# A change to a kernel

A Trainium2 kernel in Tile. Each change is traced through the code before it is run; then its result is given, and at the end why.

## The inputs

From the reference program:

~~~python
D_MODEL = 1024
BATCH = 1
SEQ = 256
DEPTH = 2
PLE_DIM = 256
N_EVEN = (DEPTH + 1) // 2
N_ODD = DEPTH // 2
DA_HEADS = 4
DA_HEAD_DIM = 64
DA_V_DIM = 2 * DA_HEAD_DIM
DA_QK_WIDTH = DA_HEADS * 2 * DA_HEAD_DIM
DA_WIDTH = DA_HEADS * DA_V_DIM
ROPE_THETA = 500000.0
ROT_DIM = DA_HEAD_DIM // 4
Q_BLOCK = 128
SC_WIDTH = 512
SC_WIDTH_CONV = 3
EVEN_IN_WIDTH = 3 * DA_QK_WIDTH // 2 * 2 // 2 * 0 + DA_QK_WIDTH * 2 + DA_WIDTH + 3 * SC_WIDTH
GM_WIDTH = D_MODEL
GM_GROUPS = 8
GM_GROUP_CH = GM_WIDTH // GM_GROUPS
GM_CHUNK = 128
D_FF = 2816
N_EXPERTS = 8
TOP_K = 2
MOE_BLOCK = 256
RMS_EPS = 1e-6
LN_EPS = 1e-5
kernel_name = "hybrid_diffattn_shortconv_gmlp_moe_ple"
_drawn_inputs = setup_inputs
def setup_inputs(seed: int = 0) -> dict:
    key = jax.random.key(seed)
    ks = list(jax.random.split(key, 40))
    cnt = [0]
    def nk():
        cnt[0] += 1
        return ks[cnt[0] - 1]
    def nrm(shape, scale):
        return scale * jax.random.normal(nk(), shape, jnp.float32)
    def gain(shape):
        return 1.0 + nrm(shape, 0.05)
    x = nrm((BATCH, SEQ, D_MODEL), 1.0)
    p = nrm((DEPTH, BATCH, SEQ, PLE_DIM), 1.0)
    positions = (jax.random.randint(nk(), (BATCH, 1), 0, 1024, jnp.int32)
                 + jnp.arange(SEQ, dtype=jnp.int32)[None, :])
    dsc = D_MODEL ** -0.5
    return {
        "x": x,
        "p": p,
        "positions": positions,
        "ln_mix": gain((DEPTH, D_MODEL)),
        "ln_ffn": gain((DEPTH, D_MODEL)),
        "ln_ple": gain((DEPTH, D_MODEL)),
        "a_w_in": nrm((N_EVEN, D_MODEL, EVEN_IN_WIDTH), dsc),
        "a_lambda": nrm((N_EVEN, 4, DA_HEAD_DIM), 0.1),
        "a_subln": gain((N_EVEN, DA_V_DIM)),
        "a_conv_w": nrm((N_EVEN, SC_WIDTH, SC_WIDTH_CONV), SC_WIDTH_CONV ** -0.5),
        "a_w_out": nrm((N_EVEN, DA_WIDTH + SC_WIDTH, D_MODEL), (DA_WIDTH + SC_WIDTH) ** -0.5),
        "ffn_w1": nrm((N_EVEN, D_MODEL, D_FF), dsc),
        "ffn_w3": nrm((N_EVEN, D_MODEL, D_FF), dsc),
        "ffn_w2": nrm((N_EVEN, D_FF, D_MODEL), D_FF ** -0.5),
        "c_w_in": nrm((N_ODD, D_MODEL, 2 * GM_WIDTH), dsc),
        "c_ln_g": gain((N_ODD, GM_WIDTH)),
        "c_ln_b": nrm((N_ODD, GM_WIDTH), 0.02),
        "c_w_s": nrm((N_ODD, GM_GROUPS, GM_CHUNK, GM_CHUNK), GM_CHUNK ** -0.5),
        "c_b_s": 1.0 + nrm((N_ODD, GM_GROUPS, GM_CHUNK), 0.1),
        "c_w_out": nrm((N_ODD, GM_WIDTH, D_MODEL), GM_WIDTH ** -0.5),
        "router_w": nrm((N_ODD, D_MODEL, N_EXPERTS), dsc),
        "moe_w1": nrm((N_ODD, N_EXPERTS, D_MODEL, D_FF), dsc),
        "moe_w3": nrm((N_ODD, N_EXPERTS, D_MODEL, D_FF), dsc),
        "moe_w2": nrm((N_ODD, N_EXPERTS, D_FF, D_MODEL), D_FF ** -0.5),
        "ple_gate": nrm((DEPTH, D_MODEL, D_MODEL), dsc),
        "ple_proj": nrm((DEPTH, PLE_DIM, D_MODEL), PLE_DIM ** -0.5),
        "final_norm": gain((D_MODEL,)),
    }
def setup_inputs(seed=0):
    import zlib
    import numpy as np
    out = dict(_drawn_inputs(seed))
    spreads = {}
    factors = {'ln_ple': 3.459, 'c_ln_b': 4.948, 'c_ln_g': 3.056}
    for name, (base, spread) in spreads.items():
        noise = np.random.default_rng([zlib.crc32(name.encode()), seed]).standard_normal(out[name].shape)
        drawn = base * np.exp(spread * noise) if base else spread * noise
        out[name] = jnp.asarray(drawn.astype(out[name].dtype))
    for name, factor in factors.items():
        out[name] = (out[name] * factor).astype(out[name].dtype)
    return out
~~~

## The kernel

This version passes the check below. Parts that the changes do not touch are left out, as marked.

~~~python
import math
from contextlib import ExitStack
import numpy as np
import concourse.bass as bass
import concourse.tile as tile
from concourse import mybir
# ... lines 7 to 12 stand in the diff
ALU = mybir.AluOpType
AX = mybir.AxisListType
PSUM = bass.MemoryType.PSUM
P = 128
D = 1024
F = 2816
NE = 8
CAP = 128
SLICES = [384] * 6 + [256] * 2
SOFF = [sum(SLICES[:i]) for i in range(len(SLICES))]
# ... lines 23 to 40 stand in the diff
        off = 0
        for n in lens:
            self.chunks.append((i, off, n))
            off += n
    def rows(self, units):
        total = sum(u[3] for u in units)
        room = total % RAWC or RAWC
        i = 0
        while i < len(units):
            j, n = i, 0
            while j < len(units) and n < room:
                n += units[j][3]
                j += 1
            assert n == room
            parts, off, a = [], 0, i
            while a < j:
                b = a + 1
                while b < j and units[b][0] is units[a][0] and units[b][2:] == units[a][2:] \
                        and units[b][1] == units[b - 1][1] + 1:
                    b += 1
                w, k, c0, n1 = units[a]
                src = w[k * P:(k + b - a) * P, c0:c0 + n1].rearrange("(k p) f -> p k f", p=P)
                parts.append((off, n1, b - a, src))
                off += n1 * (b - a)
                a = b
            r = room % CVC or CVC
            self.add(parts, [r] + [CVC] * ((room - r) // CVC))
            i, room = j, RAWC
    def slab(self, w, s):
        n = SLICES[s]
# ... lines 71 to 91 stand in the diff
        self.n_conv += 1
        if self.n_conv == len(self.chunks) or self.chunks[self.n_conv][0] != ti:
            self.loaded.pop(0)
# ... lines 95 to 101 stand in the diff
        hi, lo, m = self.cur
        o = self.pos
        self.pos += n
        assert self.pos <= m
        return hi[:, o:o + n], lo[:, o:o + n]
@with_exitstack
def decoder_trunk(ctx: ExitStack, tc: tile.TileContext, x, p, positions, ln_mix, ln_ffn, ln_ple, a_w_in,
                  a_lambda, a_subln, a_conv_w, a_w_out, ffn_w1, ffn_w3, ffn_w2, c_w_in, c_ln_g, c_ln_b,
                  c_w_s, c_b_s, c_w_out, router_w, moe_w1, moe_w3, moe_w2, ple_gate, ple_proj, final_norm,
                  out, stop=None):
# ... lines 112 to 125 stand in the diff
            ring = fixed[name]
# ... lines 127 to 151 stand in the diff
    pp1, pg1 = ple_proj[1], ple_gate[1]
    st.rows([(pp0, k, 0, 1024) for k in range(2)])
    for s in range(NSL):
        st.slab(ffn_w1[0], s)
        st.slab(ffn_w3[0], s)
    w2f = ffn_w2[0]
    st.rows([(w2f, k, 0, 1024) for k in range(22)])
    st.rows([(pg0, k, 0, 1024) for k in range(8)])
    for c in (1024, 0):
        st.rows([(ci, k, c, 1024) for k in range(8)])
    st.rows([(co, k, 0, 1024) for k in range(8)])
    def w2rows(w, s):
        return [(w, SOFF[s] // P + j, 0, 1024) for j in range(SLICES[s] // P)]
    steps = [(e, s) for e in range(NE) for s in range(NSL)]
# ... lines 166 to 195 stand in the diff
    G.iota(iota, pattern=[[1, P]], base=0, channel_multiplier=0, allow_small_or_imprecise_dtypes=True)
    ident = cst.tile([P, P], F32, name="ident")
# ... lines 198 to 221 stand in the diff
        def lo(self, k, tb=None):
# ... lines 223 to 232 stand in the diff
            for j in range(4):
                c = (q * 4 + j) * P
                T.transpose(b[:, j * P:(j + 1) * P], src[:, c:c + P], ident)
            bv = b.rearrange("p (a c) -> p a c", a=4)
            hi = tr.h[q][:, :, tb * P:(tb + 1) * P]
            S.activation(hi, bv, AF.Copy)
            V.tensor_sub(tr.l[q][:, :, tb * P:(tb + 1) * P], bv, hi.bitcast(F32))
    def norm_T(g, name, keep=False):
        tr, kept = Tr(name), []
        for tb in range(2):
            hn = t4(name="hn")
# ... lines 244 to 247 left out
    def mm3(o, ah, al, bh, bl, first, last, **kw):
        T.matmul(o, ah, bh, start=first, stop=False, **kw)
        T.matmul(o, ah, bl, start=False, stop=False, **kw)
        T.matmul(o, al, bh, start=False, stop=last, **kw)
    def lin_tok(tr, ks, banks, first=0, last=0, done=None, hook=None):
# ... lines 253 to 256 left out
        for gi, grp in enumerate(groups):
            ws = [st.take(512) for _ in grp]
# ... lines 259 to 281 left out
        for tb in range(2):
# ... lines 283 to 293 left out
    V.tensor_scalar(kk, kk, MAGIC, None, op0=ALU.subtract)
# ... lines 295 to 297 left out
    for c in (c1, c2, c3):
        V.scalar_tensor_tensor(ang, kk, -c, ang, op0=ALU.mult, op1=ALU.add)
    V.tensor_scalar(ang, ang, 3.1415925, -3.1415925, op0=ALU.min, op1=ALU.max)
    sin = cst.tile([P, 2, 8], F32, name="sin")
    cos = cst.tile([P, 2, 8], F32, name="cos")
    S.activation(sin, ang, AF.Sin)
    S.activation(cos, ang, AF.Sin, scale=0.5)
    V.tensor_mul(cos, cos, cos)
    V.tensor_scalar(cos, cos, -2.0, 1.0, op0=ALU.mult, op1=ALU.add)
    lam = cst.tile([P, 1], F32, name="lam")
    ls = cst.tile([P, 2], F32, name="ls")
    junk = t4(name="junk")
    for i in range(2):
        V.scalar_tensor_tensor(junk[:, :64], lam_in[:, i * 128:i * 128 + 64], 1.0,
                               lam_in[:, i * 128 + 64:i * 128 + 128], op0=ALU.mult, op1=ALU.mult,
# ... lines 313 to 331 stand in the diff
            cb = cos[:, tb:tb + 1, :].to_broadcast([P, 16, 8])
            sb = sin[:, tb:tb + 1, :].to_broadcast([P, 16, 8])
            r = t4((P, 4, 16, 8), name="rope")
            t1, t2 = t[:, :, 0:8], t[:, :, 8:16]
            V.tensor_mul(r[:, 0], t1, cb)
# ... lines 337 to 341 left out
            yield
            for hf, dst in ((0, qT), (1, kT)):
                b = bank("qkT")
                for j in range(4):
                    c = hf * 512 + j * P
# ... lines 347 to 403 stand in the diff
        bv = b.rearrange("p (a c) -> p a c", a=4)
        hi = cat.h[0][:, :, qb * P:(qb + 1) * P]
# ... lines 406 to 440 stand in the diff
            V.tensor_scalar(cv[:, j], cg[:, j], cw[:, j, 2:3], None, op0=ALU.mult)
            V.scalar_tensor_tensor(cv[:, j, 1:], cg[:, j, :255], cw[:, j, 1:2], cv[:, j, 1:],
                                   op0=ALU.mult, op1=ALU.add)
            V.scalar_tensor_tensor(cv[:, j, 2:], cg[:, j, :254], cw[:, j, 0:1], cv[:, j, 2:],
                                   op0=ALU.mult, op1=ALU.add)
    def conv_out(i, b):
# ... lines 447 to 474 stand in the diff
            for j in range(2):
                T.transpose(b[:, j * 256 + tb * P:j * 256 + (tb + 1) * P], pt[:, tb, j * P:(j + 1) * P], ident)
        bv = b.rearrange("p (a c) -> p a c", a=2)
        S.activation(pT[0], bv, AF.Copy)
        V.tensor_sub(pT[1], bv, pT[0].bitcast(F32))
        bk = [[bank("pp") for _ in range(2)] for _ in range(2)]
        for k in range(2):
            for hf in range(2):
                wh, wl = st.take(512)
# ... lines 484 to 497 stand in the diff
                sl = slice(hf * 512, (hf + 1) * 512)
                S.activation(gt[:, sl], bk[tb][hf], AF.Sigmoid)
                V.tensor_mul(gt[:, sl], gt[:, sl], pps[tb][:, sl])
                V.tensor_add(h[:, tb, sl], h[:, tb, sl], gt[:, sl])
        lin_tok(hT, range(8), bk, 4, 6, done)
# ... lines 503 to 512 stand in the diff
        for bks in (ab, b3):
            for k in range(8):
                wh, wl = st.take(SLICES[s])
                feat_piece(hT, k, wh, wl, nb, bks, 0, k == 0, k == 7)
        gt = t4((P, 4, 256), name="sil")
        for i in range(len(ab)):
            n = min(2, nb - 2 * i)
            f0 = SOFF[s] // P + 2 * i
            sl = gt[:, 2 * i:2 * i + n].rearrange("p a c -> p (a c)")
            S.activation(sl, ab[i][:, :n * 256], AF.Silu)
            V.tensor_mul(sl, b3[i][:, :n * 256], sl)
            for j in range(n):
# ... lines 525 to 531 stand in the diff
    ple(g_ple0, pps)
# ... lines 533 to 567 stand in the diff
        vn.append(t)
    lin_tok(hT, range(8), bk, 4, 6, vdone)
    ub = [bank("up") for _ in range(4)]
    for k in range(8):
# ... lines 572 to 578 stand in the diff
    for i in range(4):
        b = bank("sgp")
        for j in range(2):
            gi = 2 * i + j
            for tb in range(2):
                T.matmul(b[:, j * 256 + tb * P:j * 256 + (tb + 1) * P], vn[tb][:, gi * P:(gi + 1) * P],
                         wsT[:, gi], start=j == 0 and tb == 0, stop=True, skip_group_check=True)
        tmp = t4((P, 2, 2, P), name="sgt")
        V.tensor_add(tmp, b.rearrange("p (a t c) -> p a t c", a=2, t=2),
                     bs[:, 2 * i:2 * i + 2][:, :, None, :].to_broadcast([P, 2, 2, P]))
        tv = tmp.rearrange("p a t c -> p a (t c)")
        V.tensor_mul(tv, tv, uT[i // 2][:, (i % 2) * 2:(i % 2) * 2 + 2])
        hi = sg.h[i // 2][:, (i % 2) * 2:(i % 2) * 2 + 2]
# ... lines 592 to 601 stand in the diff
    rank = cst.tile([P, 2, NE], F32, name="rank")
    for tb in range(2):
        t = t4(name="hnk")
        rms(tb, g_ffn1, t)
        hn.append(t)
        tT = t4((P, 8, P), name="hnT")
        for q in range(2):
            b = bank("tp")
            for j in range(4):
                c = (q * 4 + j) * P
                T.transpose(b[:, j * P:(j + 1) * P], t[:, c:c + P], ident)
            S.activation(tT[:, q * 4:q * 4 + 4].rearrange("p a c -> p (a c)"), b, AF.Copy)
        b = bank("lg")
        for k in range(8):
            T.matmul(b[:, :NE], tT[:, k], rw[:, k], start=k == 0, stop=k == 7)
        lg = sm(NE, name="lg")
        V.tensor_copy(lg, b[:, :NE])
# ... lines 619 to 636 left out
        V.scalar_tensor_tensor(Gt[:, tb], oh[:, NE:], g0[:, 1:2], Gt[:, tb], op0=ALU.mult, op1=ALU.add)
    b = bank("rk")
    T.matmul(b[:, 0:NE], before, A[:, 0], start=True, stop=True, skip_group_check=True)
    T.matmul(b[:, NE:2 * NE], before, A[:, 1], start=False, stop=False, skip_group_check=True)
    T.matmul(b[:, NE:2 * NE], ones, A[:, 0], start=False, stop=True, skip_group_check=True)
    T.matmul(b[:, 2 * NE:3 * NE], ones, A[:, 0], start=False, stop=False, skip_group_check=True)
    T.matmul(b[:, 2 * NE:3 * NE], ones, A[:, 1], start=False, stop=True, skip_group_check=True)
    V.tensor_scalar(rank, A, -1e4, 1e4, op0=ALU.mult, op1=ALU.add)
    V.tensor_add(rank.rearrange("p t e -> p (t e)"), b[:, 0:2 * NE], rank.rearrange("p t e -> p (t e)"))
    cnt = cst.tile([P, NE + 1], F32, name="cnt")
    V.tensor_copy(cnt[:, :NE], b[:, 2 * NE:3 * NE])
    V.reduce_max(cnt[:, NE:NE + 1], cnt[:, :NE], axis=AX.X)
    cnt_i = cst.tile([P, NE + 1], I32, name="cnt_i")
    V.tensor_copy(cnt_i, cnt)
    rank2 = cst.tile([P, 2, NE], F32, name="rank2")
    V.tensor_scalar(rank2, rank, -float(CAP), None, op0=ALU.add)
    def prep(e, rk):
# ... lines 654 to 660 stand in the diff
                k = q * 4 + j
                for tb in range(2):
                    T.matmul(b[:, j * P:(j + 1) * P], hn[tb][:, k * P:(k + 1) * P], so[:, tb],
                             start=j == 0 and tb == 0, stop=tb == 1, skip_group_check=True)
            hi = xh[:, q * 4:q * 4 + 4].rearrange("p a c -> p (a c)")
            S.activation(hi, b, AF.Copy)
            V.tensor_sub(xl[:, q * 4:q * 4 + 4].rearrange("p a c -> p (a c)"), b, hi.bitcast(F32))
        b = bank("gp")
        for tb in range(2):
            T.transpose(b[:, tb * P:(tb + 1) * P], so[:, tb], ident)
        for tb in range(2):
            T.matmul(b[:, 256:257], so[:, tb], Gt[:, tb, e:e + 1], start=False, stop=tb == 1,
                     skip_group_check=True)
        gs = ohp.tile([P, 256], F32R, tag="gs", name="gs")
        S.activation(gs, b[:, :256], AF.Copy)
        gg = ohp.tile([P, 1], F32, tag="gg", name="gg")
        V.tensor_copy(gg, b[:, 256:257])
        return dict(xh=xh, xl=xl, gs=gs, gg=gg, y=None)
    def up(c, s, stream):
# ... lines 680 to 691 stand in the diff
    def turn(g, s):
        n = SLICES[s]
# ... lines 694 to 700 stand in the diff
    def down(c, s, t, stream):
        if c["y"] is None:
            c["y"] = [bank("y") for _ in range(2)]
        nb = SLICES[s] // P
        for j in range(nb):
            for hf in range(2):
                wh, wl = stream.take(512)
# ... lines 708 to 714 stand in the diff
            V.scalar_tensor_tensor(c["yl"][:, sl], c["y"][hf], c["gg"], c["yh"][:, sl].bitcast(F32),
                                   op0=ALU.mult, op1=ALU.subtract)
    def combine(c):
        for tb in range(2):
            for hf in range(2):
                sl = slice(hf * 512, (hf + 1) * 512)
                b = bank("cb")
# ... lines 722 to 728 stand in the diff
            g = up(ctxs[e], s, stream)
            if done is not None:
                combine(done)
                done = None
            if prev is not None:
                pe, ps, pt = prev
                down(ctxs[pe], ps, pt, stream)
                if ps == NSL - 1:
# ... lines 737 to 754 stand in the diff
    with tc.If(cmax > CAP):
# ... lines 756 to 762 stand in the diff
                experts(es, rank2, st2)
# ... lines 764 to 773 stand in the diff
        'a_w_out', 'ffn_w1', 'ffn_w3', 'ffn_w2', 'c_w_in', 'c_ln_g', 'c_ln_b', 'c_w_s', 'c_b_s', 'c_w_out',
        'router_w', 'moe_w1', 'moe_w3', 'moe_w2', 'ple_gate', 'ple_proj', 'final_norm']
_OUTS = [((1, 256, 1024), 'float32')]
def kernel(**inputs):
    import concourse.bacc as _bacc
    from concourse.bass_utils import run_bass_kernel_spmd as _run
    nc = _bacc.Bacc("TRN2", target_bir_lowering=False, num_devices=1)
    arrays, args = {}, []
    for name in _INS:
        a = np.ascontiguousarray(inputs[name])
        arrays[f"in_{name}_dram"] = a
        args.append(nc.dram_tensor(f"in_{name}_dram", a.shape, mybir.dt.from_np(a.dtype),
                                   kind="ExternalInput").ap())
    for i, (shape, dtype) in enumerate(_OUTS):
        args.append(nc.dram_tensor(f"out_{i}_dram", shape, mybir.dt.from_np(np.dtype(dtype)),
# ... lines 789 to 793 left out
~~~

## The check

Each version is built for the chip and then run in the instruction-level simulator with its race detector on. The run must end, and the outputs must be finite and agree with the reference within bounds. A version can fail by a data race, a semaphore race, a deadlock, NaN or inf, wrong values, a read of memory that it has not written, or a refusal by the build. The simulator fills memory that was never written with NaN and refuses most reads of bytes that still belong to an earlier tile. Tile gives a tile its slot at its first write; tiles of one tag take their slots in the order in which the code first writes them, while other ready work may be reordered; a deadlock over slots is found when the kernel is built. The race detector takes semaphore waits and drains, with what follows from them, as order. Queue order serves between TensorE's matmuls and transposes, except in the row-tile case below; on another engine it does not order a compute instruction's write after an earlier compute instruction's read, whatever the distance. It also counts as data races, when nothing orders them, two engines on one PSUM bank and 32-partition quadrant, reads included; two matmuls from different row tiles of one tiling mode into one bank and quadrant; and two Pool instructions in which different Q7 cores both read or both write the same 16 partitions, the cores being counted from each operand's start partition. A wait on an engine's compute instruction covers its earlier compute instructions. Most reads of SBUF or PSUM bytes last written under another tensor's name are refused, padding included.

## Change 1, to the kernel above

~~~diff
--- before.py
+++ after.py
@@ -7,6 +7,7 @@
 from concourse._compat import with_exitstack
 F32 = mybir.dt.float32
 F32R = mybir.dt.float32r
+BF = mybir.dt.bfloat16
 I32 = mybir.dt.int32
 U32 = mybir.dt.uint32
 AF = mybir.ActivationFunctionType
@@ -23,18 +24,15 @@
 NSL = len(SLICES)
 RAWC = 3072
 CVC = 1536
-MANUAL = False
-RAWB = 6
-CVB = 3
-T4B = 20
+RAWA, RAWB = 5, 3
+CVA, CVB = 3, 1
 class Stream:
-    def __init__(self, nc, raw_pool, cv_pool, depth, ring=None):
-        self.ring = ring
-        self.nc, self.rp, self.cp, self.depth = nc, raw_pool, cv_pool, depth
+    def __init__(self, nc, raws, cvs, ring=None):
+        self.nc, self.raws, self.cvs, self.ring = nc, raws, cvs, ring
         self.specs, self.loaded, self.n_load = [], [], 0
         self.chunks, self.ready, self.n_conv = [], [], 0
         self.cur, self.pos, self.n_use = None, 0, 0
-        self.limit = None
+        self.limit, self.base, self.n_spare = None, 0, 0
     def add(self, parts, lens):
         i = len(self.specs)
         self.specs.append(parts)
@@ -71,21 +69,33 @@
         src = w[:, SOFF[s]:SOFF[s] + n].rearrange("(k p) f -> p k f", p=P)
         self.add([(0, n, 8, src)], [4 * n, 4 * n])
     def prefetch(self):
-        while self.n_load < len(self.specs) and len(self.loaded) < self.depth:
+        depth = sum(n for _, n in self.raws) if not self.ring else len(self.ring)
+        while self.n_load < len(self.specs) and len(self.loaded) < depth:
             if self.ring:
-                t = self.ring[self.n_load % len(self.ring)]
+                t = self.ring[self.n_load % depth]
             else:
-                t = self.rp.tile([P, RAWC], F32, tag="raw", name="raw")
+                q = (self.n_load - self.base) % depth
+                pool = self.raws[0][0] if q < self.raws[0][1] else self.raws[1][0]
+                t = pool.tile([P, RAWC], F32, tag="raw", name="raw")
             for off, w, m, src in self.specs[self.n_load]:
                 self.nc.sync.dma_start(t[:, off:off + w * m].rearrange("p (k f) -> p k f", k=m), src)
             self.loaded.append((self.n_load, t))
             self.n_load += 1
+    def spare(self):
+        n = len(self.loaded) + self.n_spare
+        depth = sum(n for _, n in self.raws)
+        q = (self.n_load + self.n_spare - self.base) % depth
+        assert n < depth and self.n_load == len(self.specs)
+        self.n_spare += 1
+        return (self.raws[0][0] if q < self.raws[0][1] else self.raws[1][0]).tile([P, RAWC], F32, tag="raw",
+                                                                                 name="raw")
     def _convert(self):
         ti, off, n = self.chunks[self.n_conv]
         idx, raw = self.loaded[0]
         assert idx == ti
-        hi = self.cp.tile([P, CVC], F32R, tag="whi", name="whi")
-        lo = self.cp.tile([P, CVC], F32R, tag="wlo", name="wlo")
+        cp = self.cvs[self.n_conv % len(self.cvs)]
+        hi = cp.tile([P, CVC], F32R, tag="whi", name="whi")
+        lo = cp.tile([P, CVC], F32R, tag="wlo", name="wlo")
         self.nc.scalar.activation(hi[:, :n], raw[:, off:off + n], AF.Copy)
         self.nc.vector.tensor_sub(lo[:, :n], raw[:, off:off + n], hi[:, :n].bitcast(F32))
         self.ready.append((hi, lo, n))
@@ -95,7 +105,7 @@
             self.prefetch()
     def take(self, n):
         if self.cur is None or self.pos == self.cur[2]:
-            while self.n_conv < min(self.limit or len(self.chunks), self.n_use + CVB):
+            while self.n_conv < min(self.limit or len(self.chunks), self.n_use + len(self.cvs)):
                 self._convert()
             self.cur, self.pos = self.ready.pop(0), 0
             self.n_use += 1
@@ -112,14 +122,16 @@
     nc = tc.nc
     V, S, T, G = nc.vector, nc.scalar, nc.tensor, nc.gpsimd
     cst = ctx.enter_context(tc.tile_pool(name="cst", bufs=1))
-    rawp = ctx.enter_context(tc.tile_pool(name="rawp", bufs=RAWB))
-    cvp = ctx.enter_context(tc.tile_pool(name="cvp", bufs=CVB))
-    t4p = ctx.enter_context(tc.tile_pool(name="t4p", bufs=T4B))
     smp = ctx.enter_context(tc.tile_pool(name="smp", bufs=4))
     ohp = ctx.enter_context(tc.tile_pool(name="ohp", bufs=2))
-    psp = ctx.enter_context(tc.tile_pool(name="psp", bufs=8, space=PSUM))
-    if MANUAL:
-        ctx.enter_context(tc.manual_schedule())
+    psp = ctx.enter_context(tc.tile_pool(name="psp", bufs=4, space=PSUM))
+    rawp = ctx.enter_context(tc.tile_pool(name="rawp", bufs=RAWA))
+    cvp = ctx.enter_context(tc.tile_pool(name="cvp", bufs=CVA))
+    t4p = ctx.enter_context(tc.tile_pool(name="t4p", bufs=6))
+    scope = ExitStack()
+    ctx.enter_context(scope)
+    cvp2 = scope.enter_context(tc.tile_pool(name="cvp2", bufs=CVB))
+    big = [scope.enter_context(tc.tile_pool(name="t4b", bufs=14))]
     fixed = {}
     def t4(shape=(P, 1024), dt=F32, name="t4"):
         if name in fixed:
@@ -127,25 +139,30 @@
             ring.append(ring.pop(0))
             return ring[-1]
         return t4p.tile(list(shape), dt, tag="t4", name=name)
-    def bank(name="bank"):
-        return psp.tile([P, 512], F32, tag="bank", name=name)
+    def tb4(shape=(P, 1024), dt=F32, name="tb4"):
+        if name in fixed:
+            return t4(shape, dt, name)
+        return big[0].tile(list(shape), dt, tag="tb4", name=name)
+    def bank(name="bank", g="B"):
+        return psp.tile([P, 512], F32, tag="bank" + g, name=name)
     def sm(n=1, dt=F32, name="s"):
         return smp.tile([P, n], dt, tag=f"s{n}{dt}", name=name)
     def bcast(src, n, off=0):
         return bass.AP(tensor=src.tensor, offset=src.offset + off, ap=[[0, P], [1, n]])
     h = cst.tile([P, 2, D], F32, name="h")
     xs = x[0].rearrange("(t p) d -> p t d", p=P)
-    for tb in range(2):
-        nc.sync.dma_start(h[:, tb], xs[:, tb])
-    def gain(src, i):
+    def gain(src, i, eng=nc.gpsimd):
         t = t4(name="gain")
-        nc.sync.dma_start(t, bcast(src, D, i * D))
+        eng.dma_start(t, bcast(src, D, i * D))
         return t
-    g_mix0 = gain(ln_mix, 0)
-    st = Stream(nc, rawp, cvp, RAWB)
+    nc.sync.dma_start(h[:, 0], xs[:, 0])
+    g_mix0 = gain(ln_mix, 0, nc.sync)
+    nc.sync.dma_start(h[:, 1], xs[:, 1])
+    st = Stream(nc, [(rawp, RAWA)], [cvp] * CVA + [cvp2] * CVB)
     wi = a_w_in[0]
     CQK, CV, CB, CC, CH = 0, 1024, 1536, 2048, 2560
-    st.rows([(wi, k, CQK, 1024) for k in range(8)] + [(wi, k, c, 512) for c in (CV, CC, CH, CB) for k in range(8)])
+    st.rows([(wi, 0, CQK, 1024)])
+    st.rows([(wi, k, CQK, 1024) for k in range(1, 8)] + [(wi, k, c, 512) for c in (CV, CC, CH, CB) for k in range(8)])
     wo = a_w_out[0]
     st.rows([(wo, k, 0, 1024) for k in (4, 5, 6, 7, 0, 1, 2, 3)])
     pp0, pg0, ci, co = ple_proj[0], ple_gate[0], c_w_in[0], c_w_out[0]
@@ -166,30 +183,33 @@
     m1 = [moe_w1[0, e] for e in range(NE)]
     m3 = [moe_w3[0, e] for e in range(NE)]
     m2 = [moe_w2[0, e] for e in range(NE)]
-    def add_steps(stream, steps):
+    def add_steps(stream, steps, extra=None):
         prev = None
         for e, s in steps:
             stream.slab(m1[e], s)
             stream.slab(m3[e], s)
             if prev is not None:
                 stream.rows(w2rows(m2[prev[0]], prev[1]))
+            if extra and (e, s) == extra[0]:
+                stream.rows(extra[1])
             prev = (e, s)
         stream.rows(w2rows(m2[prev[0]], prev[1]))
-    add_steps(st, steps)
+    moe_tile, moe_chunk = len(st.specs), len(st.chunks)
+    at_pp1 = (NE - 1, 3)
+    add_steps(st, steps, (at_pp1, [(pp1, k, 0, 1024) for k in range(2)]))
     st.limit = len(st.chunks)
-    st.rows([(pp1, k, 0, 1024) for k in range(2)])
     st.rows([(pg1, k, 0, 1024) for k in range(8)])
+    st.prefetch()
     pos_i = cst.tile([P, 2], I32, name="pos_i")
-    nc.sync.dma_start(pos_i, positions.rearrange("o (t p) -> p (o t)", p=P))
+    nc.gpsimd.dma_start(pos_i, positions.rearrange("o (t p) -> p (o t)", p=P))
     lam_in = cst.tile([P, 256], F32, name="lam_in")
-    nc.sync.dma_start(lam_in, bcast(a_lambda, 256))
+    nc.gpsimd.dma_start(lam_in, bcast(a_lambda, 256))
     subl = cst.tile([P, 1], F32, name="subl")
-    nc.sync.dma_start(subl, a_subln.rearrange("o p -> p o"))
+    nc.gpsimd.dma_start(subl, a_subln.rearrange("o p -> p o"))
     cw = cst.tile([P, 4, 3], F32, name="cw")
-    nc.sync.dma_start(cw, a_conv_w[0].rearrange("(j p) w -> p j w", p=P))
+    nc.gpsimd.dma_start(cw, a_conv_w[0].rearrange("(j p) w -> p j w", p=P))
     rw = cst.tile([P, 8, NE], F32, name="rw")
-    nc.sync.dma_start(rw, router_w[0].rearrange("(k p) e -> p k e", p=P))
-    st.prefetch()
+    nc.gpsimd.dma_start(rw, router_w[0].rearrange("(k p) e -> p k e", p=P))
     jp = cst.tile([P, P], F32, name="jp")
     G.iota(jp, pattern=[[1, P]], base=0, channel_multiplier=-1, allow_small_or_imprecise_dtypes=True)
     iota = cst.tile([P, P], F32, name="iota")
@@ -198,24 +218,26 @@
     V.tensor_scalar(ident, jp, 0.0, None, op0=ALU.is_equal)
     before = cst.tile([P, P], F32, name="before")
     V.tensor_scalar(before, jp, 0.0, None, op0=ALU.is_gt)
-    maskneg = cst.tile([P, P], F32, name="maskneg")
-    V.tensor_scalar(maskneg, jp, 0.0, -1e30, op0=ALU.is_gt, op1=ALU.mult)
+    identb = cst.tile([P, P], BF, name="identb")
+    V.tensor_scalar(identb, jp, 0.0, None, op0=ALU.is_equal)
+    maskb = cst.tile([P, P], BF, name="maskb")
+    V.tensor_scalar(maskb, jp, 0.0, -1e30, op0=ALU.is_gt, op1=ALU.mult)
     ones = cst.tile([P, P], F32, name="ones")
     V.memset(ones, 1.0)
     mhalf = cst.tile([P, 4], F32, name="mhalf")
     V.memset(mhalf, -0.5)
-    def rstd_of(ss, n, eps, m=1):
+    def rstd_of(ms, eps, m=1):
         v = sm(m, name="var")
-        V.tensor_scalar(v, ss, 1.0 / n, eps, op0=ALU.mult, op1=ALU.add)
+        G.tensor_scalar(v, ms, eps, None, op0=ALU.add)
         r = sm(m, name="rstd")
         G.tensor_tensor(r, v, mhalf[:, :m], op=ALU.pow)
         return r
-    def split_t4(shape, name):
-        return t4(shape, F32R, name + "h"), t4(shape, F32R, name + "l")
     class Tr:
-        def __init__(self, name, nb=8):
-            self.h = [t4((P, 4, 256), F32R, name + "h") for _ in range((nb + 3) // 4)]
-            self.l = [t4((P, 4, 256), F32R, name + "l") for _ in range((nb + 3) // 4)]
+        def __init__(self, name, nb=8, small=0):
+            nt = (nb + 3) // 4
+            al = [tb4] * (nt - small) + [t4] * small
+            self.h = [f((P, 4, 256), F32R, name + "h") for f in al]
+            self.l = [f((P, 4, 256), F32R, name + "l") for f in al]
         def hi(self, k, tb=None):
             a = self.h[k // 4][:, k % 4]
             return a if tb is None else a[:, tb * P:(tb + 1) * P]
@@ -223,10 +245,12 @@
             a = self.l[k // 4][:, k % 4]
             return a if tb is None else a[:, tb * P:(tb + 1) * P]
     def rms(tb, g, dst):
-        ss = sm(name="ss")
-        S.activation(dst, h[:, tb], AF.Square, accum_out=ss)
-        r = rstd_of(ss, D, 1e-6)
-        V.scalar_tensor_tensor(dst, h[:, tb], r, g, op0=ALU.mult, op1=ALU.mult)
+        ms = sm(name="ms")
+        S.activation(dst, h[:, tb], AF.Square, scale=D ** -0.5, accum_out=ms)
+        r = rstd_of(ms, 1e-6)
+        for hf in range(2):
+            sl = slice(hf * 512, (hf + 1) * 512)
+            V.scalar_tensor_tensor(dst[:, sl], h[:, tb, sl], r, g[:, sl], op0=ALU.mult, op1=ALU.mult)
     def transpose_split(tr, src, tb, nblk=8):
         for q in range(nblk // 4):
             b = bank("tp")
@@ -313,19 +337,20 @@
                                accum_out=ls[:, i:i + 1])
     S.activation(ls, ls, AF.Exp)
     V.tensor_sub(lam, ls[:, 0:1], ls[:, 1:2])
+    nlam = cst.tile([P, 1], F32, name="nlam")
     lam_init = 0.8 - 0.6 * math.exp(0.0)
-    V.tensor_scalar(lam, lam, lam_init, None, op0=ALU.add)
+    V.tensor_scalar(nlam, lam, lam_init, -1.0, op0=ALU.add, op1=ALU.mult)
     V.tensor_scalar(subl, subl, 1.0 - lam_init, None, op0=ALU.mult)
     cat = Tr("cat")
-    qk = [t4(name="qk") for _ in range(2)]
-    vv = t4((P, 2, 512), name="v")
-    bk = [[bank("qkp") for _ in range(2)] for _ in range(2)]
+    qk = [tb4(name="qk") for _ in range(2)]
+    vv = tb4((P, 2, 512), name="v")
+    bk = [[bank("qkp", "A") for _ in range(2)] for _ in range(2)]
     lin_tok(hT, range(8), bk, 4, 6)
     for tb in range(2):
         for hf in range(2):
-            S.activation(qk[tb][:, hf * 512:(hf + 1) * 512], bk[tb][hf], AF.Copy)
-    qT = t4((P, 4, 256), name="qT")
-    kT = t4((P, 4, 256), name="kT")
+            S.activation(qk[tb][:, hf * 512:(hf + 1) * 512], bk[tb][hf], AF.Copy, scale=0.125 if hf == 0 else 1.0)
+    qT = tb4((P, 4, 256), name="qT")
+    kT = tb4((P, 4, 256), name="kT")
     def attn_pre():
         for tb in range(2):
             t = qk[tb].rearrange("p (g d) -> p g d", d=64)
@@ -347,57 +372,51 @@
                     T.transpose(b[:, j * P:(j + 1) * P], qk[tb][:, c:c + P], ident)
                 S.activation(dst[:, :, tb * P:(tb + 1) * P], b.rearrange("p (a c) -> p a c", a=4), AF.Copy)
             yield
-    W = {}
-    def attn_scores():
-        for qb in range(2):
-            n = (qb + 1) * P
-            for hd in range(4):
-                sc = [bank("sc") for _ in range(2)]
-                for c in range(2):
-                    T.matmul(sc[c][:, :n], qT[c * 64:(c + 1) * 64, hd, qb * P:(qb + 1) * P],
-                             kT[c * 64:(c + 1) * 64, hd, :n], start=True, stop=True)
-                mx = sm(2, name="mx")
-                su = sm(2, name="su")
-                e = t4((P, 4, 256), name="e")
-                for c in range(2):
-                    dg = sc[c][:, qb * P:n]
-                    V.tensor_add(dg, dg, maskneg)
-                    V.reduce_max(mx[:, c:c + 1], sc[c][:, :n], axis=AX.X)
-                V.tensor_scalar(mx, mx, -0.125, None, op0=ALU.mult)
-                for c in range(2):
-                    S.activation(e[:, c, :n], sc[c][:, :n], AF.Exp, bias=mx[:, c:c + 1], scale=0.125,
-                                 accum_out=su[:, c:c + 1])
-                V.reciprocal(su, su)
-                lr = sm(name="lr")
-                V.tensor_mul(lr, lam, su[:, 1:2])
-                V.tensor_scalar(e[:, 1, :n], e[:, 1, :n], lr, None, op0=ALU.mult)
-                V.scalar_tensor_tensor(e[:, 2, :n], e[:, 0, :n], su[:, 0:1], e[:, 1, :n],
-                                       op0=ALU.mult, op1=ALU.subtract)
-                W[qb, hd] = e
-                yield
-                if hd % 2:
-                    for hh in (hd - 1, hd):
-                        b = bank("wT")
-                        for kb in range(qb + 1):
-                            T.transpose(b[:, kb * P:(kb + 1) * P], W[qb, hh][:, 2, kb * P:(kb + 1) * P], ident)
-                        S.activation(W[qb, hh][:, 3, :n], b[:, :n], AF.Copy)
-                    yield
+    wT = [tb4((P, 4, 256), name="wTs") for _ in range(2)]
+    sums = [cst.tile([P, 2, 4], F32, name=f"sums{i}") for i in range(2)]
+    def attn_unit(qb, hd):
+        n = (qb + 1) * P
+        sc = [bank("sc") for _ in range(2)]
+        for c in range(2):
+            T.matmul(sc[c][:, qb * P:n], identb, maskb, start=True, stop=False, skip_group_check=True)
+            T.matmul(sc[c][:, :n], qT[c * 64:(c + 1) * 64, hd, qb * P:(qb + 1) * P],
+                     kT[c * 64:(c + 1) * 64, hd, :n], start=False, stop=True, skip_group_check=True)
+        nm = sm(2, name="nm")
+        su = sums[qb][:, :, hd:hd + 1]
+        e = t4((P, 3, 256), name="e")
+        for c in range(2):
+            V.tensor_reduce(nm[:, c:c + 1], sc[c][:, :n], axis=AX.X, op=ALU.max, negate=True)
+        for c in range(2):
+            S.activation(e[:, c, :n], sc[c][:, :n], AF.Exp, bias=nm[:, c:c + 1], accum_out=su[:, c])
+        lr = sm(2, name="lr")
+        V.reciprocal(lr[:, 0:1], su[:, 1])
+        V.scalar_tensor_tensor(lr[:, 1:2], su[:, 0], nlam, lr[:, 0:1], op0=ALU.mult, op1=ALU.mult)
+        V.scalar_tensor_tensor(e[:, 2, :n], e[:, 1, :n], lr[:, 1:2], e[:, 0, :n], op0=ALU.mult, op1=ALU.add)
+        b = bank("wT")
+        for kb in range(qb + 1):
+            T.transpose(b[:, kb * P:(kb + 1) * P], e[:, 2, kb * P:(kb + 1) * P], ident)
+        S.activation(wT[qb][:, hd, :n], b[:, :n], AF.Copy)
     def attn_pv(qb):
         o = bank("pv")
         for hd in range(4):
             for kb in range(qb + 1):
-                T.matmul(o[:, hd * P:(hd + 1) * P], W[qb, hd][:, 3, kb * P:(kb + 1) * P],
+                T.matmul(o[:, hd * P:(hd + 1) * P], wT[qb][:, hd, kb * P:(kb + 1) * P],
                          vv[:, kb, hd * P:(hd + 1) * P], start=hd == 0 and kb == 0, stop=kb == qb,
                          skip_group_check=True)
-        yield
-        ss = sm(4, name="ss4")
+        r0 = sm(4, name="r0")
+        V.reciprocal(r0, sums[qb][:, 0])
+        rn = sm(4, name="rn")
+        V.tensor_scalar(rn, r0, P ** -0.5, None, op0=ALU.mult)
+        ms = sm(4, name="ms4")
         ot = t4(name="ot")
         for hd in range(4):
-            S.activation(ot[:, 512:512 + P], o[:, hd * P:(hd + 1) * P], AF.Square, accum_out=ss[:, hd:hd + 1])
-        r = rstd_of(ss, P, 1e-6, 4)
+            S.activation(ot[:, 512:512 + P], o[:, hd * P:(hd + 1) * P], AF.Square, scale=rn[:, hd:hd + 1],
+                         accum_out=ms[:, hd:hd + 1])
+        r = rstd_of(ms, 1e-6, 4)
+        G.tensor_mul(r, r, r0)
         for hd in range(4):
-            S.activation(ot[:, hd * P:(hd + 1) * P], o[:, hd * P:(hd + 1) * P], AF.Copy, scale=r[:, hd:hd + 1])
-        yield
+            V.tensor_scalar(ot[:, hd * P:(hd + 1) * P], o[:, hd * P:(hd + 1) * P], r[:, hd:hd + 1], None,
+                            op0=ALU.mult)
         b = bank("oT")
         for hd in range(4):
             T.transpose(b[:, hd * P:(hd + 1) * P], ot[:, hd * P:(hd + 1) * P], ident)
@@ -406,35 +425,40 @@
         S.activation(hi, bv, AF.Copy, scale=subl)
         V.scalar_tensor_tensor(cat.l[0][:, :, qb * P:(qb + 1) * P], bv, subl, hi.bitcast(F32),
                                op0=ALU.mult, op1=ALU.subtract)
-        yield
     def attn():
         yield from attn_pre()
-        yield from attn_scores()
+        for qb in range(2):
+            for hd in range(4):
+                attn_unit(qb, hd)
+                yield
+        for qb in range(2):
+            attn_pv(qb)
+            yield
     ag = attn()
     def hook():
         next(ag, None)
-    vb = [bank("vp") for _ in range(2)]
+    vb = [bank("vp", "A") for _ in range(2)]
     for k in range(8):
         wh, wl = st.take(512)
         for tb in range(2):
             mm3(vb[tb], hT.hi(k, tb), hT.lo(k, tb), wh, wl, k == 0, k == 7)
-        if k >= 4:
+        if k % 2:
             hook()
     for tb in range(2):
         S.activation(vv[:, tb], vb[tb], AF.Copy)
-    def feat512(evac, hk):
-        bks = [bank("fp") for _ in range(2)]
+    def feat512(evac):
+        bks = [bank("fp", "A") for _ in range(2)]
         for k in range(8):
             wh, wl = st.take(512)
             feat_piece(hT, k, wh, wl, 4, bks, 0, k == 0, k == 7)
             if k % 2:
-                hk()
+                hook()
         for i in range(2):
             evac(i, bks[i])
     def half(t, i):
         return t[:, 2 * i:2 * i + 2].rearrange("p a c -> p (a c)")
-    cg = t4((P, 4, 256), name="cg")
-    cv = t4((P, 4, 256), name="cv")
+    cg = tb4((P, 4, 256), name="cg")
+    cv = tb4((P, 4, 256), name="cv")
     def conv_in(i, b):
         V.tensor_mul(half(cg, i), b, half(cg, i))
         for j in (2 * i, 2 * i + 1):
@@ -447,28 +471,21 @@
         V.tensor_mul(half(cv, i), b, half(cv, i))
         S.activation(half(cat.h[1], i), half(cv, i), AF.Copy)
         V.tensor_sub(half(cat.l[1], i), half(cv, i), half(cat.h[1], i).bitcast(F32))
-    feat512(lambda i, b: S.activation(half(cg, i), b, AF.Copy), hook)
-    feat512(conv_in, hook)
+    feat512(lambda i, b: S.activation(half(cg, i), b, AF.Copy))
+    feat512(conv_in)
+    feat512(conv_out)
     for _ in ag:
         pass
-    pvs = [attn_pv(0), attn_pv(1)]
-    def hook2():
-        for g in pvs:
-            next(g, None)
-    feat512(conv_out, hook2)
-    for g in pvs:
-        for _ in g:
-            pass
     g_ffn0 = gain(ln_ffn, 0)
-    bk = [[bank("op") for _ in range(2)] for _ in range(2)]
+    bk = [[bank("op", "A") for _ in range(2)] for _ in range(2)]
     lin_tok(cat, (4, 5, 6, 7, 0, 1, 2, 3), bk, 0, 6, residual(bk))
     if stop == "mix0":
         return finish()
     def load_p(i):
         pt = t4((P, 2, 256), name="pin")
-        nc.sync.dma_start(pt, p[i, 0].rearrange("(t p) d -> p t d", p=P))
+        nc.gpsimd.dma_start(pt, p[i, 0].rearrange("(t p) d -> p t d", p=P))
         return pt
-    def ple_p(pt):
+    def ple_p(pt, pool=None):
         pT = [t4((P, 2, 256), F32R, "pTh"), t4((P, 2, 256), F32R, "pTl")]
         b = bank("pT")
         for tb in range(2):
@@ -484,14 +501,14 @@
                 for tb in range(2):
                     mm3(bk[tb][hf], pT[0][:, k, tb * P:(tb + 1) * P], pT[1][:, k, tb * P:(tb + 1) * P],
                         wh, wl, k == 0, k == 1)
-        pps = [t4(name="pps") for _ in range(2)]
+        pps = [pool.tile([P, 1024], F32, tag="pps", name="pps") if pool else t4(name="pps") for _ in range(2)]
         for tb in range(2):
             for hf in range(2):
                 S.activation(pps[tb][:, hf * 512:(hf + 1) * 512], bk[tb][hf], AF.Copy)
         return pps
     def ple(g, pps):
         hT = norm_T(g, "hT")
-        bk = [[bank("pg") for _ in range(2)] for _ in range(2)]
+        bk = [[bank("pg", "A") for _ in range(2)] for _ in range(2)]
         def done(tb):
             gt = t4(name="gate")
             for hf in range(2):
@@ -503,10 +520,10 @@
     pin = load_p(0)
     hT = norm_T(g_ffn0, "hT")
     pps = ple_p(pin)
-    gT = Tr("gT", 22)
+    gT = Tr("gT", 22, 1)
     for s in range(NSL):
         nb = SLICES[s] // P
-        ab = [bank("ap") for _ in range(2)]
+        ab = [bank("ap", "A") for _ in range(2)]
         b3 = [bank("b3p") for _ in range(2)] if nb == 3 else [bank("b3p")]
         if nb == 2:
             ab = ab[:1]
@@ -525,7 +542,7 @@
                 S.activation(gT.hi(f0 + j), gt[:, 2 * i + j], AF.Copy)
                 V.tensor_sub(gT.lo(f0 + j), gt[:, 2 * i + j], gT.hi(f0 + j).bitcast(F32))
     g_ple0 = gain(ln_ple, 0)
-    bk = [[bank("f2") for _ in range(2)] for _ in range(2)]
+    bk = [[bank("f2", "A") for _ in range(2)] for _ in range(2)]
     lin_tok(gT, range(22), bk, 0, 6, residual(bk))
     if stop == "ffn0":
         return finish()
@@ -533,35 +550,37 @@
     if stop == "ple0":
         return finish()
     g_mix1 = gain(ln_mix, 1)
-    ws = t4((P, 8, P), name="ws")
-    nc.sync.dma_start(ws, c_w_s[0].rearrange("g t s -> t g s"))
-    bs = t4((P, 8, P), name="bs")
-    nc.sync.dma_start(bs, bcast(c_b_s, 1024).rearrange("p (g t) -> p g t", g=8))
+    ws = tb4((P, 8, P), name="ws")
+    nc.gpsimd.dma_start(ws, c_w_s[0].rearrange("g t s -> t g s"))
+    bs = tb4((P, 8, P), name="bs")
+    nc.gpsimd.dma_start(bs, bcast(c_b_s, 1024).rearrange("p (g t) -> p g t", g=8))
     g_ln = gain(c_ln_g, 0)
     b_ln = gain(c_ln_b, 0)
     G.affine_select(ws, ws, pattern=[[0, 8], [-1, P]], compare_op=ALU.is_ge, fill=0.0, base=0,
                     channel_multiplier=1)
-    wsT = t4((P, 8, P), name="wsT")
+    wsT = tb4((P, 8, P), name="wsT")
     for q in range(2):
         b = bank("wsT")
         for j in range(4):
             T.transpose(b[:, j * P:(j + 1) * P], ws[:, q * 4 + j], ident)
         S.activation(wsT[:, q * 4:q * 4 + 4].rearrange("p a c -> p (a c)"), b, AF.Copy)
     hT = norm_T(g_mix1, "hT")
-    bk = [[bank("vvp") for _ in range(2)] for _ in range(2)]
+    bk = [[bank("vvp", "A") for _ in range(2)] for _ in range(2)]
     vn = []
     def vdone(tb):
-        t = t4(name="vvn")
+        t = tb4(name="vvn")
         s2 = sm(2, name="s2")
         for hf in range(2):
             S.activation(t[:, hf * 512:(hf + 1) * 512], bk[tb][hf], AF.Gelu, accum_out=s2[:, hf:hf + 1])
         nmu = sm(name="nmu")
         V.tensor_add(nmu, s2[:, 0:1], s2[:, 1:2])
         V.tensor_scalar(nmu, nmu, -1.0 / D, None, op0=ALU.mult)
+        nms = sm(name="nms")
+        V.tensor_scalar(nms, nmu, D ** -0.5, None, op0=ALU.mult)
         ss = sm(name="ssv")
         junk = t4(name="junk")
-        S.activation(junk, t, AF.Square, bias=nmu, accum_out=ss)
-        r = rstd_of(ss, D, 1e-5)
+        S.activation(junk, t, AF.Square, bias=nms, scale=D ** -0.5, accum_out=ss)
+        r = rstd_of(ss, 1e-5)
         V.tensor_scalar(t, t, nmu, r, op0=ALU.add, op1=ALU.mult)
         V.tensor_mul(t, t, g_ln)
         V.tensor_add(t, t, b_ln)
@@ -572,7 +591,7 @@
         for hf in range(2):
             wh, wl = st.take(512)
             feat_piece(hT, k, wh, wl, 4, ub[hf * 2:hf * 2 + 2], 0, k == 0, k == 7)
-    uT = [t4((P, 4, 256), name="uT") for _ in range(2)]
+    uT = [tb4((P, 4, 256), name="uT") for _ in range(2)]
     for i in range(4):
         S.activation(uT[i // 2][:, (i % 2) * 2:(i % 2) * 2 + 2].rearrange("p a c -> p (a c)"), ub[i], AF.Gelu)
     sg = Tr("sg")
@@ -592,10 +611,17 @@
         S.activation(hi, tv, AF.Copy)
         V.tensor_sub(sg.l[i // 2][:, (i % 2) * 2:(i % 2) * 2 + 2], tv, hi.bitcast(F32))
     g_ffn1 = gain(ln_ffn, 1)
-    bk = [[bank("cop") for _ in range(2)] for _ in range(2)]
+    bk = [[bank("cop", "A") for _ in range(2)] for _ in range(2)]
     lin_tok(sg, range(8), bk, 0, 6, residual(bk))
     if stop == "mix1":
         return finish()
+    scope.close()
+    big[0] = ctx.enter_context(tc.tile_pool(name="t4m", bufs=6))
+    ppp = ctx.enter_context(tc.tile_pool(name="ppp", bufs=2))
+    rawp2 = ctx.enter_context(tc.tile_pool(name="rawp2", bufs=RAWB))
+    st.raws, st.cvs, st.base = [(rawp, RAWA), (rawp2, RAWB)], [cvp] * CVA, moe_tile
+    assert st.n_use == len(st.chunks[:moe_chunk])
+    st.prefetch()
     hn = []
     A = cst.tile([P, 2, NE], F32, name="A")
     Gt = cst.tile([P, 2, NE], F32, name="Gt")
@@ -654,7 +680,7 @@
         so = ohp.tile([P, 2, P], F32, tag="so", name="so")
         for tb in range(2):
             V.tensor_scalar(so[:, tb], iota, rk[:, tb, e:e + 1], None, op0=ALU.is_equal)
-        xh, xl = split_t4((P, 8, P), "xg")
+        xh, xl = t4((P, 8, P), F32R, "xgh"), t4((P, 8, P), F32R, "xgl")
         for q in range(2):
             b = bank("xgp")
             for j in range(4):
@@ -680,12 +706,12 @@
         n = SLICES[s]
         r = []
         for nm in ("a", "b"):
-            o = bank(nm)
+            o = bank(nm, "A")
             for k in range(8):
                 wh, wl = stream.take(n)
                 mm3(o[:, :n], c["xh"][:, k], c["xl"][:, k], wh, wl, k == 0, k == 7)
             r.append(o)
-        g = t4((P, 2, 512), name="g")
+        g = tb4((P, 2, 512), name="g")
         S.activation(g[:, 0, :n], r[0][:, :n], AF.Silu)
         V.tensor_mul(g[:, 1, :n], r[1][:, :n], g[:, 0, :n])
         return g
@@ -694,7 +720,7 @@
         b = bank("gTp")
         for j in range(n // P):
             T.transpose(b[:, j * P:(j + 1) * P], g[:, 1, j * P:(j + 1) * P], ident)
-        t = t4((P, 2, 512), F32R, name="gTe")
+        t = tb4((P, 2, 512), F32R, name="gTe")
         S.activation(t[:, 0, :n], b[:, :n], AF.Copy)
         V.tensor_sub(t[:, 1, :n], b[:, :n], t[:, 0, :n].bitcast(F32))
         return t
@@ -708,7 +734,7 @@
                 mm3(c["y"][hf], t[:, 0, j * P:(j + 1) * P], t[:, 1, j * P:(j + 1) * P], wh, wl,
                     s == 0 and j == 0, s == NSL - 1 and j == nb - 1)
     def yevac(c):
-        c["yh"], c["yl"] = split_t4((P, 1024), "y")
+        c["yh"], c["yl"] = t4((P, 1024), F32R, "yh"), t4((P, 1024), F32R, "yl")
         for hf in range(2):
             sl = slice(hf * 512, (hf + 1) * 512)
             S.activation(c["yh"][:, sl], c["y"][hf], AF.Copy, scale=c["gg"])
@@ -722,7 +748,7 @@
                 T.matmul(b, c["gs"][:, tb * P:(tb + 1) * P], c["yh"][:, sl], start=True, stop=False)
                 T.matmul(b, c["gs"][:, tb * P:(tb + 1) * P], c["yl"][:, sl], start=False, stop=True)
                 V.tensor_add(h[:, tb, sl], b, h[:, tb, sl])
-    def experts(steps, rk, stream):
+    def experts(steps, rk, stream, extra=None):
         ctxs, prev, done = {steps[0][0]: prep(steps[0][0], rk)}, None, None
         last = steps[-1][0]
         for e, s in steps:
@@ -737,18 +763,22 @@
                     yevac(ctxs[pe])
                     done = ctxs.pop(pe)
             t = turn(g, s)
-            if s == 5 and e != last:
+            if s == NSL - 1 and e != last:
                 ctxs[e + 1] = prep(e + 1, rk)
+            if extra and (e, s) == at_pp1:
+                extra()
             prev = (e, s, t)
         pe, ps, pt = prev
         down(ctxs[pe], ps, pt, stream)
         yevac(ctxs[pe])
         combine(ctxs[pe])
-    experts(steps, rank, st)
+    pin1 = load_p(1)
+    pps1 = []
+    experts(steps, rank, st, lambda: pps1.extend(ple_p(pin1, ppp)))
     if stop == "moe":
         return finish()
     cmax = nc.values_load(cnt_i[0:1, NE:NE + 1], min_val=0, max_val=256)
-    raws = [rawp.tile([P, RAWC], F32, tag="raw", name="raw") for _ in range(2)]
+    raws = [st.spare() for _ in range(2)]
     fixed.update({k: [t4(sh, dt, k) for _ in range(n)] for k, sh, dt, n in (
         ("xgh", (P, 8, P), F32R, 1), ("xgl", (P, 8, P), F32R, 1), ("g", (P, 2, 512), F32, 2),
         ("gTe", (P, 2, 512), F32R, 2), ("yh", (P, 1024), F32R, 1), ("yl", (P, 1024), F32R, 1))})
@@ -756,7 +786,7 @@
         for e in range(NE):
             ce = nc.values_load(cnt_i[0:1, e:e + 1], min_val=0, max_val=256)
             with tc.If(ce > CAP):
-                st2 = Stream(nc, rawp, cvp, 2, raws)
+                st2 = Stream(nc, [], [cvp] * CVA, raws)
                 es = [(e, s) for s in range(NSL)]
                 add_steps(st2, es)
                 st2.prefetch()
@@ -764,10 +794,10 @@
     fixed.clear()
     st.limit = None
     g_ple1 = gain(ln_ple, 1)
-    ple(g_ple1, ple_p(load_p(1)))
+    ple(g_ple1, pps1)
     g_fin = gain(final_norm, 0)
     for tb in range(2):
-        o = t4(name="o")
+        o = tb4(name="o")
         rms(tb, g_fin, o)
         nc.sync.dma_start(out[0].rearrange("(t p) d -> p t d", p=P)[:, tb], o)
 _INS = ['x', 'p', 'positions', 'ln_mix', 'ln_ffn', 'ln_ple', 'a_w_in', 'a_lambda', 'a_subln', 'a_conv_w',
~~~

### Trace

1. The diff, hunk by hunk.
   - Header: adds `BF` and replaces the constants with `RAWA, RAWB = 5, 3` and `CVA, CVB = 3, 1`.
   - Stream: takes lists of raw and conversion pools, adds `spare()`, and picks the raw pool by `(n_load - base) % depth`.
   - Pools: `psp` now has `bufs=4` with tags `bankA` and `bankB`; `t4p` falls from 20 slots to 6; new scoped `cvp2` and `t4b` (14).
   - Loads: small loads move to the gpsimd queue; the `pp1` rows move into the expert stream after (7, 3).
   - Constants and norms: `identb`, `maskb`, `nlam`; rms scales by `D ** -0.5` inside Square.
   - Attention: the mask is added by a matmul, the row max is negated, and normalization is deferred to `attn_pv`.
   - FFN and gMLP: many tiles move to `tb4`, many banks to tag A.
   - After mix1: `scope.close()`, then `t4m` (6), `ppp` (2), `rawp2` (3).
   - MoE: `up` banks go to A; g and gTe go to `tb4`; prep of e+1 moves from s == 5 to s == NSL-1; `pin1` and `extra` are new.
   - Overflow path: `raws` comes from `st.spare()`; `fixed` is unchanged. Tail: `ple(g_ple1, pps1)`.

2. Space before `scope.close()`. Per partition: raw 5 × 12288 = 61440; cvp 3 × 12288 = 36864; t4p 6 × 4096 = 24576; cvp2 12288; t4b 14 × 4096 = 57344. Sum 192512. The printed cst tiles come to about 13400 (h 8192, lam_in 1024, five P×P fp32 2560, two bf16 512, the rest small), ohp about 4160, smp roughly 900. The total is near 211000 against about 208 KiB. After the close, 24576 + 8192 + 36864 = 69632 equals 12288 + 57344 = 69632, so the second phase costs the same. Left-out lines may add small cst or smp tiles, so the margin is thin but printed lines do not exceed it.

3. Mask matmul. For qb = 1, `T.matmul(sc[c][:, qb * P:n], identb, maskb, start=True, ...)` clears the bank's bits and writes columns 128..255. The second, with start=False over 0..255, overwrites 0..127, where the bit is clear, and adds on 128..255. The Trainium skill's PSUM page states exactly this for a matmul without `first_mm`. Does the c = 1 matmul on rows 64..127 meet another 64-row tile in its bank? No: each c has its own `sc[c]`, and the other writer uses all 128 rows, a different mode. It closes, short of how the detector treats a full tile before a half tile, which the Trainium skill does not say.

4. Attention algebra. `e[:, 2] = e1 * (-lam * su0 / su1) + e0`, which is su0 times the wanted weights. `attn_pv` squares with `rn = r0 / sqrt(128)` and multiplies rstd by `r0 = 1/su0`. The factor 0.125 sits on hf == 0, the q half, and rotation is linear. Each `sums[qb]` column is written by `accum_out=su[:, c]` before `attn_pv(qb)` reads it. The values agree.

5. Banks before MoE, tag B limit 4. `attn_unit` holds two sc and one wT: 3. `ple_p` holds four pp after pT has been read: 4. `ub` holds 4, all read by Gelu before `sgp`. The FFN holds two b3p. Tag A: four in qkp, op, f2, pg, vvp, cop; at most two in vp, fp and ap. None exceeds 4.

6. `tb4` before MoE, 14 slots. During attention hT 4, vv, qT, kT, wTs 2, cg, cv, then cat block 0 with 2: 13; hT is finished before `conv_out` writes the cat block 1 pair. FFN: `Tr("gT", 22, 1)` gives 5 + 5 in `tb4`, plus hT 4: 14 exactly. This fits.

7. `t4` in MoE, 6 slots. Which tiles are open together?
   - `hn`: two `t4(name="hnk")`, read by every `prep`, including the one in the overflow path. 2 slots.
   - `pin1 = load_p(1)`: `t4(... name="pin")`, loaded before `experts`, read only in `extra` at (7, 3). 1 slot.
   - `prep`: `xh, xl = t4(...), t4(...)`. 2 slots.
   - `yevac`: `c["yh"], c["yl"] = t4(...), t4(...)`. 2 slots.

   By hand: iteration (0, 7) ends with `prep(1)`, after `up(0, 7)` has read the last of expert 0's xg, so those two slots pass to expert 1. Held: hn 2, pin 1, xg(1) 2, total 5. Iteration (1, 0) runs `up(1, 0)`, then `down(0, 7)`, then `yevac`: yh takes slot 6 and yl needs a seventh.

8. Can reordering free a slot for yl? The hn tiles wait on later preps; pin waits on (7, 3); yh waits on `combine(0)`, which also reads yl. That leaves xg(1), freed after `up(1, 7)`. Expert 0's `combine` writes `cb` banks, tag B, before `turn(1, 1)` writes `gTp`, also tag B. First writes of one tag keep code order, so with the second matmul reading yl the `cb` evacuation never happens, and later B tiles stand behind it as slots run out. Is one blocked `cb` enough?

9. Count: `combine` makes four `cb` tiles. The first matmul of each reads only yh, so if yh is complete all four may be first-written, and each then waits for its yl matmul. With y(0) also held until yl has been written from it (`c["y"][hf]` is read by the yl instruction), B holds two y plus two cb: 4, full. `gTp(1, 1)` cannot be written, so t(1, 1) cannot, and g(1, 2) follows t(1, 1) in tag `tb4`. `up(1, 7)` needs A banks that those g evacuations release. xg(1) is therefore never freed, and the wait is circular.

10. The pp banks at (7, 3), independently. Expert 7's two y banks have been written by `down(7, 0..2)` and stay open until `down(7, 7)`. `extra` calls `ple_p`, whose unchanged line `bk = [[bank("pp") for _ in range(2)] for _ in range(2)]` uses tag B, four banks all open across k = 0, 1. That is 2 + 4 = 6 over 4. The y banks need `turn(7, 4)` and later, whose `gTp` is first written after the pp tiles in the same tag. Again a cycle.

11. Overflow path. `fixed.update({k: [t4(sh, dt, k) ...` draws 1 + 1 + 2 + 2 + 1 + 1 = 8 tiles from `t4p` while hn holds 2: 10 over 6. These are kept for reuse over the experts, so this too exceeds the slots.

12. Weighing. The earliest fault is yl in iteration (1, 0): seven open `t4` tiles in six slots, certain on every order that keeps code order within a tag. The pp banks and the fixed tiles repeat the fault with their own counts. Thin SBUF space is the remaining alternative, and it fits on the printed lines. The forecast is a slot cycle found when the kernel is built.

Verdict before the run: it deadlocks (chance of passing: 4 in 100).

### Result

The version deadlocked.

~~~text
DeadlockException: Deadlock detected!
Tile so_7568 (needed by I-7569, InstTensorScalarPtr from kernel.py::682) is waiting for a slot of tag 'so' (without tag= or offset=, a tile's tag is its name) of pool 'ohp' (bufs=2); all of that tag's slots are held by so_5748, so_6658.
Tile yl_4970 (needed by I-4972, InstTensorScalarPtr from kernel.py::741) is waiting for a slot of tag 't4' of pool 't4p' (bufs=6); all of that tag's slots are held by hnk_3855, hnk_3907, pin_3974, xgh_4841, xgl_4842, yh_4969.
Tile cb_5063 (needed by I-5064, InstMatmult from kernel.py::748) is waiting for a slot of tag 'bankB' of pool 'psp' (bufs=4); all of that tag's slots are held by cb_5055, cb_5059, y_4161, y_4162.
Tile raw_5198 (needed by I-5199, InstDMACopy from kernel.py::81) is waiting for a slot of tag 'raw' (without tag= or offset=, a tile's tag is its name) of pool 'rawp' (bufs=5); all of that tag's slots are held by raw_4895, raw_4930, raw_4958, raw_5003, raw_5038.
Tile whi_5160 (needed by I-5162, InstActivation from kernel.py::99) is waiting for a slot of tag 'whi' (without tag= or offset=, a tile's tag is its name) of pool 'cvp' (bufs=3); all of that tag's slots are held by whi_5018, whi_5034, whi_5144.
Tile raw_5164 (needed by I-5165, InstDMACopy from kernel.py::81) is waiting for a slot of tag 'raw' (without tag= or offset=, a tile's tag is its name) of pool 'rawp2' (bufs=3); all of that tag's slots are held by raw_4821, raw_5090, raw_5129.
If the tiles on a line above must be live at the same time, raise bufs= for their tag or give some of them another tag.
  line 820, in kernel: with tile.TileContext(nc) as tc:
~~~

## Trying a fix

Step 7 found it: the `t4` line's six holders are its hnk pair, pin_3974, xgh_4841, xgl_4842 and yh_4969, and yl_4970 is its seventh. The `bankB` line shows step 9's two cb plus y_4161, y_4162. Steps 10 and 11's bank("pp") and `fixed` overruns need mending too.

~~~diff
--- before.py
+++ after.py
@@ -495,5 +495,5 @@
         S.activation(pT[0], bv, AF.Copy)
         V.tensor_sub(pT[1], bv, pT[0].bitcast(F32))
-        bk = [[bank("pp") for _ in range(2)] for _ in range(2)]
+        bk = [[bank("pp", "A") for _ in range(2)] for _ in range(2)]
         for k in range(2):
             for hf in range(2):
@@ -735,5 +735,5 @@
                     s == 0 and j == 0, s == NSL - 1 and j == nb - 1)
     def yevac(c):
-        c["yh"], c["yl"] = t4((P, 1024), F32R, "yh"), t4((P, 1024), F32R, "yl")
+        c["yh"], c["yl"] = tb4((P, 1024), F32R, "yh"), tb4((P, 1024), F32R, "yl")
         for hf in range(2):
             sl = slice(hf * 512, (hf + 1) * 512)
@@ -780,5 +780,5 @@
     cmax = nc.values_load(cnt_i[0:1, NE:NE + 1], min_val=0, max_val=256)
     raws = [st.spare() for _ in range(2)]
-    fixed.update({k: [t4(sh, dt, k) for _ in range(n)] for k, sh, dt, n in (
+    fixed.update({k: [(t4 if k in ("xgh", "xgl") else tb4)(sh, dt, k) for _ in range(n)] for k, sh, dt, n in (
         ("xgh", (P, 8, P), F32R, 1), ("xgl", (P, 8, P), F32R, 1), ("g", (P, 2, 512), F32, 2),
         ("gTe", (P, 2, 512), F32R, 2), ("yh", (P, 1024), F32R, 1), ("yl", (P, 1024), F32R, 1))})
~~~

No pool grows. `t4` holds hn 2, pin 1, xg 2; at (7, 3) pTl reuses pin's slot, making six. `t4m` needs about five of six with yh and yl. The four pp use tag A once g(7, 3) has emptied a and b. Overflow takes four `t4` and exactly six `tb4` slots. Remaining risks are faults the deadlock hid: the full-tile mask matmul before a half-row one, and left-out lines. Passing is more likely than not. Chance of passing: 77 in 100.

The patched version passed the check.

The run confirms that the build finds no cycle and the check passes; the patched version was not run on a chip. It cures the fault. No run tested the three hunks apart. The cause's "`bank("pp")` [...] overruns need mending too" is false: two `pp` banks can finish before the other two are written. That edit is unneeded, and `up(7, 4)` may now wait for `pp` banks in tag A. No other place shows the fault.

## Why change 1 failed

The rule comes from the stated Tile behaviour and the message: a tile takes its slot at its first write and keeps it until its last use, so all tiles of a tag that are live together must fit in `bufs`. Before the change `t4p` had 20 slots, and `load_p(1)` ran after the experts. The `fixed` shortage follows the same rule: it came when the pool fell to 6.

On a chip. The build stops while the instructions are being ordered, so no program exists and nothing reaches a chip.

The trace in hindsight. Step 7 decided it, and step 8's reason that no slot comes free holds.

Step 10 is false where it has "B, four banks all open across k = 0, 1" and "2 + 4 = 6 over 4". The chunk that holds the k = 0, hf = 1 weights also holds those for k = 1, hf = 0, so those weights can be ready. The k = 1, hf = 0 matmuls need only their own banks and can run ahead of the blocked hf = 1 ones. Two `pp` banks then finish, are evacuated and free their slots: 2 + 2 = 4. This rests on the code, since the patched version moved `pp` to tag A. Step 12's "The pp banks and the fixed tiles repeat the fault" is false for the `pp` half.

Step 9's "g(1, 2) follows t(1, 1) in tag `tb4`" holds by code order within the tag, but the message lists no `tb4` wait, so it is not shown to be what stops `up(1, 7)`.

Step 11's count holds, and the patched version removes that shortage, though no run tested it alone. Its pools are unchanged, so step 2's space doubt closes. Step 3's open point about the detector closes too: the mask matmuls are unchanged and passed.

To carry over. When a change shrinks a tile pool, count every tile of the tag that is live at the tightest iteration, including early-loaded tiles read only much later. Before calling an accumulation group too large for its banks, check whether part of it can finish first through ready work.
